# A change to a kernel

A Trainium2 kernel in raw Bass. Each change is traced through the code before it is run; then its result is given, and at the end why.

## The inputs

From the reference program:

~~~python
D_MODEL = 1024
BATCH = 1
SEQ = 256
DEPTH = 1
D_MIX = D_MODEL
D_CONF = D_MIX // 4
D_ATT = D_MIX // 4
D_SC = D_MIX // 4
D_POOL = D_MIX - D_CONF - D_ATT - D_SC
HEAD_DIM = 64
N_ATT_HEADS = D_ATT // HEAD_DIM
CONF_KERNEL = 31
SC_KERNEL = 3
POOL_WINDOWS = (2, 4, 8, 16)
N_POOL_GROUPS = len(POOL_WINDOWS)
POOL_GROUP_DIM = D_POOL // N_POOL_GROUPS
D_FF = 4 * D_MODEL
D_PLE = 256
Q_BLOCK = 128
EPS = 1e-6
SPLITS = (2 * D_CONF, D_ATT, D_ATT, D_ATT, N_ATT_HEADS, D_SC, D_SC, D_SC, D_POOL)
D_IN = sum(SPLITS)
SPLIT_IDX = tuple(int(s) for s in np.cumsum(SPLITS)[:-1])
DEPTH_2 = 2
N_EVEN = (DEPTH_2 + 1) // 2
N_ODD = DEPTH_2 // 2
ROPE_THETA = 10000.0
MLA_HEADS = 8
MLA_Q_LORA = 384
MLA_KV_LORA = 256
MLA_NOPE = 64
MLA_ROPE = 32
MLA_V = 64
DIFF_HEADS = 4
DIFF_HD = 64
DIFF_V = 2 * DIFF_HD
A_IN = MLA_Q_LORA + MLA_KV_LORA + MLA_ROPE + 2 * DIFF_HEADS * 2 * DIFF_HD + DIFF_HEADS * DIFF_V
A_MIX = MLA_HEADS * MLA_V + DIFF_HEADS * DIFF_V
SSM_HEADS = 8
def setup_inputs(seed=0):
    out = dict(first_inputs(seed))
    for name, value in second_inputs(seed + 1).items():
        if name != "x":
            out[name + "_2"] = value
    return out
def setup_inputs(seed=0):
    import zlib
    import numpy as np
    out = dict(_drawn_inputs(seed))
    spreads = {}
    factors = {'b_forget': 8.0,
     'conf_ln_g': 2.872,
     'conf_ln_b': 7.677,
     'pool_scale': 2.773,
     'g_ple_pre': 5.235,
     'a_q_norm_2': 8.0,
     'a_kv_norm_2': 8.0,
     'a_lq1_2': 5.757,
     'a_lk1_2': 200.0,
     'a_subln_2': 9.11,
     's_conv_b_2': 6.762,
     's_d_2': 200.0,
     's_norm_2': 39.65,
     'h_g_norm_2': 72.714,
     'h_lower_bound_2': 8.0,
     'norm_ffn_2': 5.936,
     'a_lq2_2': 5.433,
     'a_lk2_2': 4.901,
     's_dt_bias_2': 8.0,
     's_a_log_2': 8.0}
    for name, (base, spread) in spreads.items():
        noise = np.random.default_rng([zlib.crc32(name.encode()), seed]).standard_normal(out[name].shape)
        drawn = base * np.exp(spread * noise) if base else spread * noise
        out[name] = jnp.asarray(drawn.astype(out[name].dtype))
    for name, factor in factors.items():
        out[name] = (out[name] * factor).astype(out[name].dtype)
    return out
~~~

## The kernel

This version passes the check below. Parts that the changes do not touch are left out, as marked.

~~~python
from contextlib import ExitStack
import numpy as np
import concourse.bass as bass
from concourse import mybir
ALU = mybir.AluOpType
ACT = mybir.ActivationFunctionType
F32 = mybir.dt.float32
F32R = mybir.dt.float32r
BF16 = mybir.dt.bfloat16
I32 = mybir.dt.int32
AX = mybir.AxisListType.X
EPS = 1e-6
# ... lines 13 to 58 left out
    def up(self, name, *step):
        s, by = STEPS_OF.get(name, name), 16 if name.startswith("dma") else 1
        n = self.now.get(s, 0) + by
        self.now[s] = n
        assert self.value.setdefault((name, step), n) == n, (name, step)
        return self.semaphore(s), by
    def at(self, name, *step):
        return self.semaphore(STEPS_OF.get(name, name)), self.value[name, step] if self.filled else 1
# ... lines 67 to 74 left out
HALF = (slice(0, 512), slice(512, 1024))
def tokens(tb):
    return slice(128 * tb, 128 * tb + 128)
def program(nc, D, out):
    with ExitStack() as ctx:
# ... lines 80 to 87 left out
        up, at = tally.up, tally.at
        ps = [ctx.enter_context(nc.psum_tensor(f"ps{i}", [128, 512], F32)) for i in range(8)]
# ... lines 90 to 95 left out
        xf = sb("xf", [128, 8, 256])
        xhl = sb("xhl", [128, 8, 2, 256], F32R)
        xh, xl = (xhl[:, :, i, :] for i in range(2))
# ... lines 99 to 154 left out
        sc.at = 9088
# ... lines 156 to 226 left out
        S = {}
# ... lines 228 to 260 left out
        def halves_ready(i):
            return at("dve_lo", i)
# ... lines 263 to 276 left out
        ACC = {1: ((6, 0), (7, 2)), 2: ((6, 0), (3, 1)), 3: ((7, 2), (3, 1)), 4: ((4, 2), (7, 3)), 5: ((7, 1), (0, 2)),
# ... lines 278 to 303 left out
        def tensor(e):
            def mm(o, a, b, start, stop):
                return e.matmul(o, a, b, start=start, stop=stop, skip_group_check=True)
# ... lines 307 to 312 left out
            def weight(i):
                return [y.rearrange("p (k n) -> p k n", k=slots[i][1]) for y in (high_of(i), low_of(i))]
            def feat(i, o, between=None):
                wH, wL = weight(i)
                kt, nt = slots[i][1], slots[i][2] // 128
                e.wait_ge(*at("act_high", i))
                for t in range(nt):
# ... lines 320 to 323 left out
                    if t == 0:
                        e.wait_ge(*halves_ready(i))
# ... lines 326 to 329 left out
                d.then_inc(*up("pe_slot", i))
            def feat_parts(i, banks):
                wH, wL = weight(i)
                kt = slots[i][1]
                e.wait_ge(*at("act_high", i))
                for t in range(2):
# ... lines 336 to 338 left out
                    if t == 0:
                        e.wait_ge(*halves_ready(i))
                    for k in range(kt):
                        d = mm(ps[banks[t]][:, 0:256], wL[:, k, c], xh[:, k, :], False, k == kt - 1)
                d.then_inc(*up("pe_slot", i))
            def tok(i, outs, tb, k0=0, first=True, final=True, x=(xh, xl), x_low=None, free=()):
                wH, wL = weight(i)
                kt, s = slots[i][1], tokens(tb)
                if tb == 0:
                    e.wait_ge(*at("act_high", i))
# ... lines 349 to 358 left out
                if tb == 0:
                    e.wait_ge(*halves_ready(i))
# ... lines 361 to 363 left out
                if tb == 1:
                    d.then_inc(*up("pe_slot", i))
                return d
            def tok_pair(i, bank, tb, early=False, x_low=None, between=(None, None), singly=False):
# ... lines 368 to 371 left out
                if tb == 0:
                    e.wait_ge(*at("act_high", i))
                if early:
                    for j in (i, i + 1):
                        if j > i:
                            e.wait_ge(*at("act_high", j))
                        for k in range(8):
                            mm(o[:, place(i, j)], xh[:, k, s], weight(j)[0][:, k, :], j == i and k == 0, False)
                else:
                    if tb == 0:
                        e.wait_ge(*at("act_high", i + 1))
# ... lines 383 to 390 left out
                if singly:
                    e.wait_ge(*halves_ready(i))
                    for j in (i, i + 1):
                        for k in range(8):
                            if j > i and k in (0, 4):
                                e.wait_ge(*(halves_ready(j) if k else at("dve_lo_half", j)))
# ... lines 397 to 402 left out
                if tb == 0:
                    e.wait_ge(*halves_ready(i))
                    e.wait_ge(*halves_ready(i + 1))
                for k in range(8 - tb):
                    d = mm(both, xh[:, k, s], wL[:, k, :, :], False, k == 7)
                if tb == 1:
                    for j in (i, i + 1):
                        d = mm(o[:, place(i, j)], xh[:, 7, s], weight(j)[1][:, 7, :], False, True)
                        d.then_inc(*up("pe_slot", j))
# ... lines 412 to 421 left out
            def project(n, sl, i, tb, order, x_low=None, free=()):
                tok(sl[i], sums(n, tb), tb, 2 * i, i == order[0], False, x_low=x_low, free=free)
            def project_half(n, sl, i, tb, half, x_low=None, between=None):
                s, c, o = tokens(tb), HALF[half], ps[ACC[n][tb][half]][:, :]
                wH, wL = weight(sl[i])
                if (tb, half) == (0, 0):
                    e.wait_ge(*at("act_high", sl[i]))
                for k in range(2):
                    mm(o, xh[:, 2 * i + k, s], wH[:, k, c], False, False)
                if x_low:
                    e.wait_ge(*x_low)
                for k in range(2):
                    mm(o, xl[:, 2 * i + k, s], wH[:, k, c], False, False)
                if between:
                    between()
                if (tb, half) == (0, 0):
                    e.wait_ge(*halves_ready(sl[i]))
                for k in range(2):
                    d = mm(o, xh[:, 2 * i + k, s], wL[:, k, c], False, k == 1)
                d.then_inc(*(up("pe_slot", sl[i]) if (tb, half) == (1, 1) else up("pe_sums", n, tb, half)))
            def project_end(n, sl, tb, half, order, x_low=None, between=None):
                s, c, o = tokens(tb), HALF[half], ps[ACC[n][tb][half]][:, :]
                for i in order[2:]:
                    wH, wL = weight(sl[i])
                    if (tb, half) == (0, 0):
                        e.wait_ge(*at("act_high", sl[i]))
                    for x in (xh, xl):
                        if x is xl and i == order[2] and x_low:
# ... lines 450 to 452 left out
                        if between and i == order[2] and x is xh:
                            between()
                    if (n, i, tb) == (6, order[3], 0):
                        e.wait_ge(*(halves_ready(sl[i]) if half else at("dve_lo_half", sl[i])))
                    elif (tb, half) == (0, 0):
                        e.wait_ge(*halves_ready(sl[i]))
                    for k in range(2):
                        d = mm(o, xh[:, 2 * i + k, s], wL[:, k, c], False, i == order[3] and k == 1)
                    if (tb, half) == (1, 1):
                        d.then_inc(*up("pe_slot", sl[i]))
# ... lines 463 to 471 left out
            def first_mixer():
# ... lines 473 to 483 left out
                wH, wL = weight(S["a"])
                for n, (w, x) in enumerate(((wH, xh), (wH, xl), (wL, xh))):
                    for t in range(2):
                        if n == 0:
                            e.wait_ge(*(at("act_high", 0) if t else at("pool_first_high")))
                        elif n == 2:
                            e.wait_ge(*(halves_ready(S["a"]) if t else at("dve_first_low")))
# ... lines 491 to 495 left out
                d.then_inc(*up("pe_slot", S["a"]))
                feat(S["b"], ps[5])
                for n, (w, x) in enumerate(((wfr[0], xh), (wfr[0], xl), (wfr[1], xh))):
# ... lines 499 to 569 left out
                forget_turn(0)
                forget_turn(1)
                feat(S["sb"], ps[3])
                sl, order = S["out"], (3, 2, 1, 0)
                e.wait_ge(*at("act_forget_turned", 1))
                forget_logits(3)
                e.wait_ge(*at("dve_forget_max", 2, 1))
                forget_mix(0)
                e.wait_ge(*at("dve_forget_max", 1, 1))
# ... lines 579 to 615 stand in the diff
                project_half(1, sl, 0, 1, 0)
                norm_turn(1, 0)
                project_half(1, sl, 0, 1, 1)
            def ffn(l):
                ups, down, n, gated = UP[l], DOWN[l], len(DOWN[l]), l != "ff"
                head, s = HEADS[l], NORM[l]
                def head_pair(tb, c):
                    turning = lambda: norm_turn(s, 1)
                    d = tok_pair(ups[c][0] if gated else ups[2 * c][0], HEAD[l][tb][c], tb, (tb, c) == (0, 0),
# ... lines 625 to 637 left out
                def down_block(j, tb, halves=(0, 1)):
                    x = [y[:, j % 3, :].rearrange("p (k n) -> p k n", k=2) for y in (fh, fl)]
                    tok(down[j], [(ps[ACC[s_next][tb][c]][:, :], HALF[c]) for c in halves], tb, 0, j == 0, False, x)
                def down_end(tb, half):
                    for j in range(n - 3, n):
                        wH, wL = weight(down[j])
                        if (tb, half) == (0, 0):
                            e.wait_ge(*halves_ready(down[j]))
                            e.wait_ge(*at("dve_hidden_low", l, j))
                        for k in range(2):
                            c = slice(256 * k + 128 * tb, 256 * k + 128 * tb + 128)
                            d = mm3(ps[ACC[s_next][tb][half]][:, :], fh[:, j % 3, c], fl[:, j % 3, c], wH[:, k, HALF[half]],
                                    wL[:, k, HALF[half]], False, j == n - 1 and k == 1)
                        if (tb, half) == (1, 1):
                            d.then_inc(*up("pe_slot", down[j]))
                    if (tb, half) != (1, 1):
                        d.then_inc(*up("pe_sums", s_next, tb, half))
                def down_end_blocks():
                    for j in range(n - 3, n):
                        wH, wL = weight(down[j])
                        for half in range(2):
                            for k in range(2):
# ... lines 660 to 662 left out
                                d = mm3(ps[ACC[s_next][1][half]][:, :], fh[:, j % 3, c], fl[:, j % 3, c], wH[:, k, HALF[half]],
                                        wL[:, k, HALF[half]], False, j == n - 1 and k == 1)
                            if (j, half) == (n - 1, 0):
                                d.then_inc(*up("pe_sums", s_next, 1, 0))
                        d.then_inc(*up("pe_slot", down[j]))
# ... lines 668 to 725 left out
            def gate():
                bank, order = ((4, 5), (6, 0)), (0, 1, 2, 3)
                e.wait_ge(*at("dve_p_low"))
                d = tok(S["proj"], [(ps[bank[0][c]][:, :], HALF[c]) for c in range(2)], 0, x=phl)
                d.then_inc(*up("pe_proj"))
                norm_turn(2, 0)
                tok(S["proj"], [(ps[bank[1][c]][:, :], HALF[c]) for c in range(2)], 1, x=phl)
                e.wait_ge(*at("act_xh", 2, 0, 1))
                project(3, S["gate"], order[0], 0, order, free=(at("dve_xl", 2, 0, 0), at("dve_xl", 2, 0, 1)))
                for i in order[1:3]:
                    project(3, S["gate"], i, 0, order)
# ... lines 737 to 741 left out
                for i in order[:3]:
                    project(3, S["gate"], i, 1, order, at("dve_xl", 2, 1, 1) if i == order[0] else None)
# ... lines 744 to 760 left out
            def differential(tb, name, i, part):
                j, s, o = S[name][i], tokens(tb), ps[{"dq": (7, 2), "dk": (3, 1)}[name][tb]]
                w = weight(j)[part == 2]
                if tb == 0 and part == 0:
                    e.wait_ge(*at("act_high", j))
                elif tb == 0 and part == 2:
                    e.wait_ge(*halves_ready(j))
                for k in range(4):
                    d = mm(o[:, :], (xl if part == 1 else xh)[:, 4 * i + k, s], w[:, k, :], i == part == 0 and k == 0,
                           i == 1 and part == 2 and k == 3)
                if part == 2:
                    if tb == 1:
                        d.then_inc(*up("pe_slot", j))
# ... lines 774 to 800 left out
            def attention():
# ... lines 802 to 940 left out
                sl, order = S["aout"], (2, 3, 0, 1)
# ... lines 942 to 959 left out
            def recurrent():
# ... lines 961 to 1100 left out
                sl, order = S["sout"], (0, 1, 2, 3)
                e.wait_ge(*at("act_silu", 1))
                e.wait_ge(*at("act_part_high", 6, 0, 0))
# ... lines 1104 to 1106 left out
                e.wait_ge(*at("act_part_high", 6, 0, 1))
                project(6, sl, 0, 1, order, at("dve_mix3_low", 0, 1))
                e.wait_ge(*at("act_part_high", 6, 1, 0))
# ... lines 1110 to 1123 left out
        def scalar(e):
# ... lines 1125 to 1133 left out
            def highs(upto):
                while high[0] <= min(upto, len(slots) - 1):
                    i = high[0]
                    e.wait_ge(*at(f"dma_raw{i % NRAW}", i))
                    if i >= NW:
                        e.wait_ge(*at("pe_slot", i - NW))
                    e.activation(high_of(i), raw_of(i), ACT.Copy).then_inc(*up("act_high", i))
                    high[0] += 1
            def norm_high(n, tb):
                for c in range(2):
# ... lines 1144 to 1149 left out
                    e.activation(xh[:, 4 * c:4 * c + 4, tokens(tb)], x, ACT.Copy).then_inc(*up("act_xh", n, tb, c))
            def part_high(t0, t1, tb, step):
                e.activation(xh[:, t0:t1, tokens(tb)], xf[:, t0:t1, tokens(tb)], ACT.Copy).then_inc(*up("act_part_high", *step))
            def norm_squares(n, tb):
                for c in range(2):
# ... lines 1155 to 1158 left out
                    square(("norm", n, tb, c), h[:, tb, HALF[c]], st[:, 3 * tb + c:3 * tb + c + 1], 1.0 / 32)
            def post_squares(n, tb):
                for c in range(2):
                    if n < 3:
                        e.wait_ge(*sums_ready(n, tb, c))
                        src = ps[ACC[n][tb][c]][:, :]
                    else:
                        e.wait_ge(*at("dve_embed", tb, c))
                        src = e0[:, tb, HALF[c]]
# ... lines 1168 to 1188 left out
            def first_mixer():
# ... lines 1190 to 1192 left out
                e.activation(hs[:, 1, HALF[0]], h[:, 1, HALF[0]], ACT.Identity, scale=st[:, 5:6]).then_inc(*up("act_hs", 0))
# ... lines 1194 to 1197 left out
                e.activation(y, x, ACT.Copy).then_inc(*up("act_high", 0))
# ... lines 1199 to 1202 left out
                e.activation(wfz[0], wfg, ACT.Copy).then_inc(*up("act_forget_high"))
# ... lines 1204 to 1206 left out
                for i, (o, c) in enumerate(((idb, C_ID), (mtb, C_MT))):
                    e.activation(o[:, :], C(c), ACT.Copy).then_inc(*up("act_masks", i))
                e.wait_ge(*at("pe_slot", S["b"]))
# ... lines 1210 to 1219 left out
                e.wait_ge(*at("pe_slot", S["q"]))
                for i in range(2):
                    r = slice(64 * i, 64 * i + 64)
                    e.activation(qm.rearrange("p (t i) n -> p t i n", i=2)[r, :, i, :],
                                 ps[7][r, :].rearrange("p (t n) -> p t n", t=2), ACT.Copy, scale=0.125).then_inc(*up("act_q", i))
                taps(10, 12)
                e.wait_ge(*at("pe_slot", S["k"]))
                for i in range(2):
                    r = slice(64 * i, 64 * i + 64)
                    e.activation(kx.rearrange("p (t i) n -> p t i n", i=2)[r, :, i, :],
                                 ps[0][r, :].rearrange("p (t n) -> p t n", t=2), ACT.Copy).then_inc(*up("act_k", i))
                highs(7)
                e.wait_ge(*at("pe_slot", S["p"]))
                for tb in range(2):
                    d = e.activation(vs[:, tb, :], ps[1 + tb][:, place(S["v"], S["v"])], ACT.Copy)
                d.then_inc(*up("act_v"))
                taps(12, 14)
                e.wait_ge(*at("pe_slot", S["p"]))
                for tb in range(2):
                    d = e.activation(pv[:, tb, :], ps[1 + tb][:, place(S["v"], S["p"])], ACT.Copy)
# ... lines 1240 to 1242 left out
                e.wait_ge(*at("pe_slot", S["h"]))
                e.activation(hsb, ps[3][:, :], ACT.Copy).then_inc(*up("act_short_h"))
                highs(9)
                for t in range(2):
                    e.wait_ge(*at("pe_band", t))
                    for i in range(2):
                        r = slice(64 * i, 64 * i + 64)
                        e.activation(dT[r, t, :], ps[(5, 4)[t]][r, 256 * i:256 * i + 256], ACT.Copy).then_inc(
# ... lines 1251 to 1257 left out
                def forget_turned(i):
# ... lines 1259 to 1261 left out
                    e.activation(PTf[:, i % 3, :], ps[(4, 5, 5, 4)[i]][:, 0:384], ACT.Copy).then_inc(*up("act_forget_turned", i))
                def forget_out(i):
                    r = slice(64 * (i % 2), 64 * (i % 2) + 64)
                    e.wait_ge(*at("pe_forget_mixed", i))
                    e.activation(xf[r, 2 + i // 2, :], ps[(1, 3, 5, 1)[i]][r, 0:256], ACT.Copy).then_inc(
# ... lines 1267 to 1279 left out
                for t in range(2):
                    e.activation(xf[:, 6 + t, :], ps[2][:, 256 * t:256 * t + 256], ACT.Identity, scale=P("pool_scale", t)).then_inc(
# ... lines 1282 to 1289 left out
                e.wait_ge(*at("pe_slot", S["sb"]))
                e.wait_ge(*at("act_pool_out", 1))
                for tb in range(2):
                    part_high(6, 8, tb, (1, 3, tb))
# ... lines 1294 to 1297 left out
                for tb in range(2):
                    part_high(4, 6, tb, (1, 2, tb))
# ... lines 1300 to 1304 left out
                forget_turned(2)
                forget_turned(3)
                e.wait_ge(*at("dve_conf_normed"))
                for t in range(2):
                    e.activation(csq[:, t, :], cacc[:, t, :], ACT.Silu, scale=P("ln_g", t), bias=P("ln_b", t)).then_inc(
                        *up("act_conf_silu", t))
                forget_out(2)
                forget_out(3)
                e.wait_ge(*at("act_forget_out", 3))
# ... lines 1314 to 1324 stand in the diff
                highs(UP["ff"][1][0])
                norm_high(1, 0)
                highs(UP["ff"][2][0])
                post_squares(1, 1)
                highs(UP["ff"][3][0])
                norm_squares(1, 1)
            def ffn(l):
                ups, down, n, gated = UP[l], DOWN[l], len(DOWN[l]), l != "ff"
                head, s = HEADS[l], NORM[l]
                def head_block(tb):
                    e.wait_ge(*(at("pe_slot", ups[head - 1][-1]) if tb else at("pe_head", l)))
# ... lines 1336 to 1341 left out
                def head_turned(tb, t0, m, b):
                    e.wait_ge(*at("pe_head_turned", l, tb, t0))
                    e.activation(f6[:, t0 % 6:t0 % 6 + m, tokens(tb)], ps[b][:, 0:128 * m].rearrange("p (k n) -> p k n", k=m),
                                 ACT.Copy).then_inc(*up("act_head_high", l, tb, t0))
# ... lines 1346 to 1359 left out
                else:
# ... lines 1361 to 1364 left out
                    e.wait_ge(*at("pe_slot", down[0]))
                    head_turned(0, 6, 2, 7)
                    head_turned(1, 6, 2, 2)
                for j in range(head, n):
# ... lines 1369 to 1376 left out
                    if j >= 3:
                        e.wait_ge(*at("pe_slot", down[j - 3]))
                    e.activation(fh[:, j % 3, :], fb[:, j % 2, :], ACT.Copy).then_inc(*up("act_hidden_high", l, j))
                    if l == "ff" and j == n - 4:
                        e.wait_ge(*at("dma_pT"))
                        e.activation(phl[0][:, :, :], pT, ACT.Copy).then_inc(*up("act_p_high"))
                highs(down[n - 1] + 1)
            def gate():
                def embed(tb):
                    e.wait_ge(*(at("pe_slot", S["proj"]) if tb else at("pe_proj")))
                    for c in range(2):
                        e.activation(e0[:, tb, HALF[c]], ps[((4, 5), (6, 0))[tb][c]][:, :], ACT.Copy).then_inc(
                            *up("act_embed", tb, c))
                def sigmoids(tb):
                    for c in range(2):
                        e.wait_ge(*sums_ready(3, tb, c))
                        e.activation(sgm[:, tb, HALF[c]], ps[ACC[3][tb][c]][:, :], ACT.Sigmoid).then_inc(*up("act_gate", tb, c))
# ... lines 1394 to 1414 left out
            def attention():
# ... lines 1416 to 1418 left out
                for j in range(2):
                    for tb in range(2):
                        s, v = tokens(tb), ps[((3, 7), (1, 2))[j][tb]][:, :].rearrange("p (k n) -> p k n", k=4)
                        e.wait_ge(*at("pe_roped", j, tb))
                        if j == 0:
                            for i in range(2):
                                r = slice(64 * i, 64 * i + 64)
                                e.activation(dqm.rearrange("p (k i) n -> p k i n", i=2)[r, :, i, s], v[r], ACT.Copy,
                                             scale=0.125).then_inc(*up("act_dq", tb, i))
                        else:
                            e.activation(dkT[:, :, s], v, ACT.Copy).then_inc(*up("act_dk", tb))
# ... lines 1430 to 1432 left out
                e.wait_ge(*at("pe_slot", S["lat"][3]))
                for tb in range(2):
                    for c in range(2):
                        e.activation(lat[:, tb, 336 * c:336 * c + 336], ps[((4, 5), (6, 0))[tb][c]][:, 0:336], ACT.Copy).then_inc(
# ... lines 1437 to 1447 left out
                def map_turned(i):
# ... lines 1449 to 1457 left out
                    e.activation(o, ps[TURN_BANK[i]][:, 0:384], ACT.Copy).then_inc(*up("act_map_turned", i))
                def map_out(i):
# ... lines 1460 to 1467 left out
                    elif i % 2:
                        e.activation(xh[:, (i - 8) // 2, :], o[:, 0:256], ACT.Copy).then_inc(*up("act_mix_high", (i - 8) // 2))
                def map_back(i):
                    e.wait_ge(*at("pe_back", i))
                    e.activation(xh[:, 4 + i // 2, :], ps[BACK_BANK][:, 0:256], ACT.Identity, scale=P("subln")).then_inc(
# ... lines 1473 to 1475 left out
                e.wait_ge(*at("pe_slot", S["dv"][0]))
                for tb in range(2):
                    e.wait_ge(*at("dve_latent_x", tb, 0))
                    part_high(0, 3, tb, ("latent", 0, tb))
                tick(1, do)
                e.wait_ge(*at("pe_slot", S["dv"][1]))
                for tb in range(2):
                    e.activation(dvs[:, tb, :], ps[(3, 1)[tb]][:, :], ACT.Copy).then_inc(*up("act_dv", tb))
# ... lines 1484 to 1489 left out
                for i in range(2):
                    e.wait_ge(*at("pe_slot", S["uq"][i]))
                    e.wait_ge(*at("pe_latent_turned", 1, 1))
                    e.wait_ge(*at("dve_rope_read", "k", 1))
                    for tb in range(2):
                        v = ps[((7, 5), (6, 3))[tb][i]][:, 0:384].rearrange("p (a b) -> p a b", a=4)
                        o = qf[:, tb, 384 * i:384 * i + 384].rearrange("p (a b) -> p a b", a=4)
                        e.activation(o[:, :, 0:64], v[:, :, 0:64], ACT.Copy).then_inc(*up("act_q_latent", i, tb))
# ... lines 1498 to 1500 left out
                e.wait_ge(*at("pe_slot", S["ukv"]))
                for tb in range(2):
                    kv = kf[:, tb, :].rearrange("p (a b) -> p a b", a=8)
                    e.activation(kv[:, :, 0:64], ps[(7, 6)[tb]][:, :].rearrange("p (a b) -> p a b", a=8), ACT.Copy).then_inc(
# ... lines 1505 to 1507 left out
                    e.activation(vm[:, tb, :, :].rearrange("p j (b n) -> p j b n", b=3)[:, :, 0:3:2, :],
                                 ps[(4, 5)[tb]][:, :].rearrange("p (j b n) -> p j b n", j=4, b=2), ACT.Copy).then_inc(
                        *up("act_v_latent", tb))
                tick(6, do)
                for c in range(2):
                    for j, o in enumerate((qT, kT2)):
                        for tb in range(2):
                            e.wait_ge(*at("pe_qk_turned", j, tb, c))
                            e.activation(o[0:96, 4 * c:4 * c + 4, tokens(tb)],
                                         ps[((0, 7), (4, 6))[tb][j]][0:96, :].rearrange("p (k n) -> p k n", k=4),
                                         ACT.Copy, scale=1.0 if j else 96.0 ** -0.5).then_inc(*up("act_qk_turned", j, tb, c))
# ... lines 1519 to 1542 left out
            def recurrent():
# ... lines 1544 to 1549 left out
                e.activation(wdt_h[:, 0:64], wdt, ACT.Copy).then_inc(*up("act_dt_high"))
                def z_silu(tb):
                    e.wait_ge(*(at("pe_slot", S["z"][1]) if tb else at("pe_wide", "z")))
                    e.activation(sz[:, tb, :], ps[(3, 4)[tb]][:, :], ACT.Silu).then_inc(*up("act_z", tb))
                def hi_copy(tb):
                    e.wait_ge(*(at("pe_slot", S["hi"][1]) if tb else at("pe_wide", "hi")))
                    e.activation(hiv[:, tb, :], ps[(7, 1)[tb]][:, :], ACT.Copy).then_inc(*up("act_hi", tb))
# ... lines 1557 to 1566 left out
                for i in range(2):
                    v = ps[3 + i][:, :].rearrange("p (t n) -> p t n", t=2)
                    e.wait_ge(*at("pe_slot", S["hf"][i]))
# ... lines 1570 to 1578 left out
                for i in range(4):
                    e.wait_ge(*at("pe_slot", S["xbc"][i]))
                    e.activation(xf[:, 2 * i:2 * i + 2, :], ps[XBC_BANK[i]][:, :].rearrange("p (t n) -> p t n", t=2),
                                 ACT.Copy).then_inc(*up("act_xbc", i))
                    highs(S["xbc"][i] + 4)
                    if i == 1:
                        e.wait_ge(*at("pool_seg_rest"))
                        for n, x in enumerate((middle, rest)):
                            e.activation(T3[32 + 32 * n:40 + 32 * n, :], x[R, :], ACT.Copy).then_inc(*up("act_seg_rows", n))
# ... lines 1588 to 1590 left out
                def queries(i):
                    e.wait_ge(*at("pe_slot", S["hq"][i]))
# ... lines 1593 to 1606 left out
                for tb in range(2):
                    e.wait_ge(*at("pe_xs", tb))
                    e.activation(xs[:, tb, :], ps[(7, 1)[tb]][:, :], ACT.Copy).then_inc(*up("act_xs", tb))
# ... lines 1610 to 1617 left out
                e.activation(ST2, ps[7][:, :].rearrange("p (h n) -> p h n", h=4), ACT.Copy).then_inc(*up("act_between"))
# ... lines 1619 to 1650 left out
                for tb in range(2):
                    e.wait_ge(*(at("pe_slot", S["hg"][1]) if tb else at("pe_hg")))
# ... lines 1653 to 1682 left out
            for tb in range(2):
# ... lines 1684 to 1686 left out
                e.activation(hs[:, tb, HALF[1]], hs[:, tb, HALF[1]], ACT.Identity, scale=st[:, 3 * tb + 2:3 * tb + 3]).then_inc(
                    *up("act_out", tb))
                e.wait_ge(*at("act_out", tb))
                e.dma_start(out[tokens(tb), HALF[1]], hs[:, tb, HALF[1]]).then_inc(*up("dma_out_1", tb))
        def vector(e):
            low = [0]
            def lows(upto):
                while low[0] <= min(upto, len(slots) - 1):
                    i = low[0]
                    e.wait_ge(*at("act_high", i))
                    e.tensor_tensor(low_of(i), raw_of(i), high_of(i).bitcast(F32), ALU.subtract).then_inc(*up("dve_lo", i))
                    low[0] += 1
            def low_half(i, half, columns=False):
                n = slots[i][1] * slots[i][2] // 2
                assert i == low[0]
                if half == 0:
                    e.wait_ge(*at("act_high", i))
# ... lines 1704 to 1742 left out
            def norm_low(n, tb):
                for c in range(2):
# ... lines 1745 to 1747 left out
                    e.tensor_tensor(xl[:, t, s], x, xh[:, t, s].bitcast(F32), ALU.subtract).then_inc(*up("dve_xl", n, tb, c))
            def post_rows(n, tb, between=None):
                if n == 3:
                    for c in range(2):
                        e.wait_ge(*at("act_gate", tb, c))
                        e.tensor_tensor(e0[:, tb, HALF[c]], e0[:, tb, HALF[c]], sgm[:, tb, HALF[c]], ALU.mult).then_inc(
# ... lines 1754 to 1762 left out
                for c in range(2):
                    x = e0[:, tb, HALF[c]] if n == 3 else ps[ACC[n][tb][c]][:, :]
                    e.tensor_tensor(hs[:, tb, HALF[c]], x, ROW[n][:, HALF[c]], ALU.mult).then_inc(*up("dve_post", n, tb, c))
                e.wait_ge(*at("pool_rstd", "post", n, tb))
                for c in range(2):
                    e.wait_ge(*at("dve_post", n, tb, c))
                    e.scalar_tensor_tensor(h[:, tb, HALF[c]], hs[:, tb, HALF[c]], r, h[:, tb, HALF[c]], ALU.mult,
                                           ALU.add).then_inc(*up("dve_h", n, tb, c))
            def residual(n, tb):
                for c in range(2):
                    e.wait_ge(*sums_ready(n, tb, c))
                    e.tensor_tensor(h[:, tb, HALF[c]], h[:, tb, HALF[c]], ps[ACC[n][tb][c]][:, :], ALU.add).then_inc(
                        *up("dve_h", n, tb, c))
            def softplus(who, x, a, u, w, l, between=None):
# ... lines 1777 to 1781 left out
                e.tensor_tensor(a, u, a, ALU.subtract).then_inc(*up("dve_softplus", who, "lost"))
# ... lines 1783 to 1797 left out
            def first_mixer():
# ... lines 1799 to 1826 left out
                def taps_sum():
                    e.wait_ge(*at("dve_tap", TAPS - 1))
                    e.tensor_tensor(cacc[:, 0, :], cacc[:, 0, :], codd, ALU.add).then_inc(*up("dve_tap", TAPS))
# ... lines 1830 to 1833 left out
                e.tensor_scalar(hs[:, 1, HALF[1]], h[:, 1, HALF[1]], st[:, 5:6], None, ALU.mult).then_inc(*up("dve_hs", 0, 1, 1))
# ... lines 1835 to 1837 left out
                for t in range(2):
                    x, y, z = (z.rearrange("p (k n) -> p k n", k=8)[:, :, 128 * t:128 * t + 128]
                               for z in (raw_of(0), high_of(0), low_of(0)))
                    e.wait_ge(*(at("act_high", 0) if t else at("pool_first_high")))
                    e.tensor_tensor(z, x, y.bitcast(F32), ALU.subtract).then_inc(*(up("dve_lo", 0) if t else up("dve_first_low")))
# ... lines 1843 to 1846 left out
                e.tensor_tensor(wfz[1], wfg, wfz[0].bitcast(F32), ALU.subtract).then_inc(*up("dve_forget_low"))
# ... lines 1848 to 1887 left out
                def mix_low(i):
                    t0 = {3: 6, 2: 4, 0: 0, 1: 2}[i]
                    for tb in range(2):
                        e.wait_ge(*at("act_part_high", 1, i, tb))
                        low_part(t0, t0 + 2, tb).then_inc(*up("dve_mix_low", i, tb))
# ... lines 1893 to 1905 left out
                lows(9)
                e.wait_ge(*at("act_short_h"))
                e.wait_ge(*at("pe_slot", S["c"]))
                e.tensor_tensor(cpad[:, :, 2:258], ps[0][:, :].rearrange("p (t n) -> p t n", t=2),
                                hsb.rearrange("p (t n) -> p t n", t=2), ALU.mult).then_inc(*up("dve_short_in"))
                taps(19, 21, 26, 28)
                forget_max(2)
                taps(21, 25, 28, TAPS)
                own_sum()
# ... lines 1915 to 1924 stand in the diff
                e.wait_ge(*at("pe_slot", S["sb"]))
                e.wait_ge(*at("dve_short_tap", 1, 2))
                e.tensor_tensor(xf[:, 4:6, :], ps[3][:, :].rearrange("p (t n) -> p t n", t=2), scv, ALU.mult).then_inc(
                    *up("dve_short_out"))
                forget_max(3)
                e.wait_ge(*at("pe_conf_mean"))
                e.tensor_tensor(cacc, cacc, ps[4][:, 0:256].unsqueeze(1).to_broadcast([128, 2, 256]), ALU.subtract).then_inc(
                    *up("dve_conf_centred"))
                e.wait_ge(*at("dve_conf_centred"))
                e.tensor_tensor(csq, cacc, cacc, ALU.mult).then_inc(*up("dve_conf_square"))
                forget_inverse(3)
                mix_low(2)
                lows(10)
                e.wait_ge(*at("act_conf_std"))
                e.reciprocal(sg[:, 0:256], sg[:, 0:256]).then_inc(*up("dve_conf_rstd"))
                e.wait_ge(*at("dve_conf_rstd"))
                e.tensor_tensor(cacc, cacc, sg[:, 0:256].unsqueeze(1).to_broadcast([128, 2, 256]), ALU.mult).then_inc(
                    *up("dve_conf_normed"))
# ... lines 1943 to 1949 stand in the diff
                norm_low(1, 0)
                lows(UP["ff"][1][0])
                post_rows(1, 1)
                lows(UP["ff"][2][0])
                norm_rows(1, 1)
                for half in range(2):
                    low_half(UP["ff"][3][0], half)
            def ffn(l):
# ... lines 1958 to 1973 left out
                def head_turned(tb, t0, m, b):
                    s = tokens(tb)
                    e.wait_ge(*at("act_head_high", l, tb, t0))
                    e.tensor_tensor(l6[:, t0 % 6:t0 % 6 + m, s], ps[b][:, 0:128 * m].rearrange("p (k n) -> p k n", k=m),
                                    f6[:, t0 % 6:t0 % 6 + m, s].bitcast(F32), ALU.subtract).then_inc(
                        *up("dve_head_low", l, tb, t0))
                def add_parts(j, which, x, banks):
                    e.wait_ge(*at("pe_slot", ups[j][which]))
# ... lines 1982 to 2006 left out
                for j in range(head, n):
# ... lines 2008 to 2026 left out
                    e.tensor_tensor(fl[:, j % 3, :], fb[:, j % 2, :], fh[:, j % 3, :].bitcast(F32), ALU.subtract).then_inc(
                        *up("dve_hidden_low", l, j))
                    if l == "ff" and j == n - 4:
                        e.wait_ge(*at("act_p_high"))
                        e.tensor_tensor(phl[1][:, :, :], pT, phl[0][:, :, :].bitcast(F32), ALU.subtract).then_inc(
# ... lines 2032 to 2056 left out
            def attention():
                ropes = []
                def rope(key, dst, src, tb, nh, half, a):
# ... lines 2060 to 2072 left out
                    e.tensor_tensor(dst[:, :, 0:half], u[0], u[1], ALU.subtract)
# ... lines 2074 to 2076 left out
                for tb in range(2):
                    for j, n in enumerate(("dq", "dk")):
                        e.wait_ge(*(at("pe_slot", S[n][1]) if tb else at("pe_wide", n)))
# ... lines 2080 to 2103 left out
                def lambda_weights():
                    e.wait_ge(*at("act_lambda"))
                    e.tensor_tensor(st[:, 52:53], st[:, 50:51], st[:, 51:52], ALU.subtract).then_inc(
# ... lines 2107 to 2158 left out
                def back_low(i):
                    j = 4 + i // 2
                    e.wait_ge(*at("act_mix_high", j))
                    e.scalar_tensor_tensor(xl[:, j, :], ps[BACK_BANK][:, 0:256], P("subln"), xh[:, j, :].bitcast(F32),
                                           ALU.mult, ALU.subtract).then_inc(*up("dve_mix2_low", j))
                def latent_low(i):
                    j = (i - 8) // 2
                    if i % 2:
                        e.wait_ge(*at("act_mix_high", j))
                        e.tensor_tensor(xl[:, j, :], ps[MIX_BANK[i]][:, 0:256], xh[:, j, :].bitcast(F32), ALU.subtract).then_inc(
# ... lines 2169 to 2177 left out
                for tb in range(2):
                    e.wait_ge(*at("act_part_high", "latent", 0, tb))
# ... lines 2180 to 2187 left out
                for tb in range(2):
                    e.wait_ge(*at("act_part_high", "latent", 1, tb))
# ... lines 2190 to 2223 left out
            def between():
                e.tensor_tensor(st[:, 12:16], P("lb1", 0, 4), P("lb0", 0, 4), ALU.subtract).then_inc(*up("dve_bound"))
# ... lines 2226 to 2234 left out
            def recurrent():
# ... lines 2236 to 2238 left out
                e.tensor_tensor(wdt_l[:, 0:64], wdt, wdt_h[:, 0:64].bitcast(F32), ALU.subtract).then_inc(*up("dve_dt_low"))
# ... lines 2240 to 2460 left out
        def gpsimd(e):
# ... lines 2462 to 2556 left out
            def part(n):
                m = 128 if n == 0 else LEVELS[n - 1]
                g3, d3 = (x.rearrange("p (b m) -> p b m", m=2 * m) for x in (G.rearrange("p a b -> p (a b)"), Dd[:, n % 3, :]))
                ref = g3[:, :, m - 1:m].to_broadcast([128, 1024 // (2 * m), m])
                if n >= 3:
                    e.wait_ge(*at("dve_weighed", n - 2))
                e.tensor_tensor(d3[:, :, 0:m], ref, g3[:, :, 0:m], ALU.subtract)
                e.tensor_tensor(d3[:, :, m:2 * m], g3[:, :, m:2 * m], ref, ALU.subtract).then_inc(*up("pool_parted", n))
# ... lines 2565 to 2624 left out
    for dim, at in ((32, 0), (64, 32)):
        inv = (f(1) / np.power(f(10000.0), np.arange(0, dim, 2, dtype=f) / f(dim))).astype(f)
        ang = (pos[:, None] * inv[None, :]).astype(f)
        for tb in range(2):
# ... lines 2629 to 2696 left out
~~~

## The check

Each version is built for the chip and then run in the instruction-level simulator with its race detector on. The run must end, and the outputs must be finite and agree with the reference within bounds. A version can fail by a data race, a semaphore race, a deadlock, NaN or inf, wrong values, a read of memory that it has not written, or a refusal by the build. The simulator fills memory that was never written with NaN and refuses most reads of bytes that still belong to an earlier tile.

## Change 1, to the kernel above

~~~diff
--- before.py
+++ after.py
@@ -579,37 +579,44 @@
                 e.wait_ge(*at("dve_short_in"))
                 e.wait_ge(*at("act_part_high", 1, 3, 0))
                 project(1, sl, 3, 0, order, at("dve_mix_low", 3, 0))
+                def part(i, tb, x, w, first=False):
+                    for c in range(2):
+                        for k in range(2):
+                            d = mm(ps[ACC[1][tb][c]][:, :], x[:, 2 * i + k, tokens(tb)], weight(sl[i])[w][:, k, HALF[c]],
+                                   first and k == 0, False)
+                    return d
+                e.wait_ge(*at("dve_mix_low", 3, 1))
+                part(3, 1, xh, 0, True)
+                part(3, 1, xl, 0)
                 conformer_mean()
-                e.wait_ge(*at("dve_mix_low", 3, 1))
-                project(1, sl, 3, 1, order)
+                part(3, 1, xh, 1).then_inc(*up("pe_slot", sl[3]))
                 e.wait_ge(*at("dve_short_out"))
                 forget_mix(1)
+                e.wait_ge(*at("act_part_high", 1, 2, 0))
+                e.wait_ge(*at("act_high", sl[2]))
+                part(2, 0, xh, 0)
                 conformer_variance()
                 e.wait_ge(*at("dve_forget_max", 3, 1))
                 forget_turn(2)
+                e.wait_ge(*at("act_part_high", 1, 2, 1))
+                part(2, 1, xh, 0)
+                e.wait_ge(*at("dve_mix_low", 2, 0))
+                part(2, 0, xl, 0)
                 forget_turn(3)
-                e.wait_ge(*at("act_part_high", 1, 2, 0))
-                project(1, sl, 2, 0, order, at("dve_mix_low", 2, 0))
+                e.wait_ge(*at("dve_mix_low", 2, 1))
+                part(2, 1, xl, 0)
+                e.wait_ge(*halves_ready(sl[2]))
+                part(2, 0, xh, 1)
                 forget_mix(2)
                 e.wait_ge(*at("act_conf_std"))
                 forget_mix(3)
-                for c in range(2):
-                    for k in range(2):
-                        mm(ps[ACC[1][1][c]][:, :], xh[:, 4 + k, tokens(1)], weight(sl[2])[0][:, k, HALF[c]], False, False)
                 conformer_out()
+                part(2, 1, xh, 1).then_inc(*up("pe_slot", sl[2]))
                 e.wait_ge(*at("act_part_high", 1, 1, 0))
                 project(1, sl, 1, 0, order, at("dve_mix_low", 1, 0))
                 e.wait_ge(*at("act_part_high", 1, 0, 0))
                 for half in range(2):
                     project_half(1, sl, 0, 0, half, at("dve_mix_low", 0, 0))
-                e.wait_ge(*at("dve_mix_low", 2, 1))
-                for c in range(2):
-                    for k in range(2):
-                        mm(ps[ACC[1][1][c]][:, :], xl[:, 4 + k, tokens(1)], weight(sl[2])[0][:, k, HALF[c]], False, False)
-                for c in range(2):
-                    for k in range(2):
-                        d = mm(ps[ACC[1][1][c]][:, :], xh[:, 4 + k, tokens(1)], weight(sl[2])[1][:, k, HALF[c]], False, False)
-                d.then_inc(*up("pe_slot", sl[2]))
                 e.wait_ge(*at("dve_mix_low", 1, 1))
                 project(1, sl, 1, 1, order)
                 e.wait_ge(*at("dve_mix_low", 0, 1))
@@ -1314,11 +1321,9 @@
                 for tb in range(2):
                     part_high(2, 4, tb, (1, 1, tb))
                 e.wait_ge(*at("pe_conf_out"))
-                e.activation(xf[:, 0:2, :], ps[3][:, :].rearrange("p (t n) -> p t n", t=2), ACT.Copy).then_inc(
-                    *up("act_conf_out"))
-                e.wait_ge(*at("act_conf_out"))
-                for tb in range(2):
-                    part_high(0, 2, tb, (1, 0, tb))
+                for tb in range(2):
+                    e.activation(xh[:, 0:2, tokens(tb)], ps[3][:, :].rearrange("p (t n) -> p t n", t=2)[:, :, tokens(tb)],
+                                 ACT.Copy).then_inc(*up("act_part_high", 1, 0, tb))
                 highs(13)
                 post_squares(1, 0)
                 norm_squares(1, 0)
@@ -1915,10 +1920,9 @@
                 forget_inverse(2)
                 mix_low(3)
                 taps(25, TAPS)
+                taps_sum()
                 for k in (1, 2):
                     for t in range(2):
-                        if (k, t) == (1, 1):
-                            taps_sum()
                         e.wait_ge(*(at("act_short_tap", t) if k == 1 else at("dve_short_tap", t, k - 1)))
                         e.scalar_tensor_tensor(scv[:, t, :], cpad[:, t, k:k + 256], P("sc", 3 * t + k), scv[:, t, :], ALU.mult,
                                                ALU.add).then_inc(*up("dve_short_tap", t, k))
@@ -1943,7 +1947,11 @@
                 lows(11)
                 mix_low(1)
                 lows(12)
-                mix_low(0)
+                for tb in range(2):
+                    s = tokens(tb)
+                    e.wait_ge(*at("act_part_high", 1, 0, tb))
+                    e.tensor_tensor(xl[:, 0:2, s], ps[3][:, :].rearrange("p (t n) -> p t n", t=2)[:, :, s],
+                                    xh[:, 0:2, s].bitcast(F32), ALU.subtract).then_inc(*up("dve_mix_low", 0, tb))
                 lows(13)
                 post_rows(1, 0)
                 norm_rows(1, 0)
~~~

### Trace

1. The diff, hunk by hunk.
 - PE hunk: adds `part(i, tb, x, w, first)`, which writes `ps[ACC[1][tb][c]]`. `ACC[1]` is ((6,0),(7,2)), so tb 0 uses banks 6 and 0, and tb 1 uses banks 7 and 2. `project(1, sl, 3, 1)` and `project(1, sl, 2, 0)`, and the three loops for (2,1), become calls placed between conformer and forget work. The `pe_slot` increments of `sl[3]` and `sl[2]` move.
 - ACT hunk: drops the `xf[:, 0:2]` copy and `act_conf_out`, and writes `xh[:, 0:2]` from bank 3 directly.
 - DVE hunk one: `taps_sum()` moves ahead of the short taps.
 - DVE hunk two: `mix_low(0)` becomes subtractions that read bank 3.

2. Is every product term still present once? A block needs x-high·w-high, x-low·w-high and x-high·w-low. `weight` returns [high, low], so w 0 is high.
 - (3,1): `part(3,1,xh,0,True)`, `part(3,1,xl,0)`, `part(3,1,xh,1)`.
 - (2,0): xh,0, then xl,0, then xh,1.
 - (2,1): xh,0, then xl,0, then xh,1 after `conformer_out()`.
 Each has three terms. The k slices are 2i and 2i+1: 6, 7 for i = 3 and 4, 5 for i = 2. Blocks 1 and 0 keep their calls.

3. Start flags. With `first` true, c = 0, k = 0 starts bank 7, and c = 1, k = 0 starts bank 2. Both k = 1 matmuls accumulate. Bank 7's bits are cleared once, as are bank 2's, and no later part has `first`. For tb 0, `project(1, sl, 3, 0)` starts banks 6 and 0. The PSUM page says first_mm clears a whole bank over the written quadrants; no other printed group writes banks 6, 0, 7 or 2 in this stretch. Printed neighbours are 4 and 5 (turns), 1, 3, 5, 1 (mixes), 4 (mean) and 3 (conformer out).

4. Are banks 7 and 2 free earlier? Bank 2 was read by `xf[:, 6 + t, :]` with `pool_scale`. ACT waits `act_pool_out` 1 before `part_high(6, 8, tb, ...)`, `mix_low(3)` waits those, and PE waits `dve_mix_low` (3,1). That closes bank 2. Bank 7's read for `qm` was long before on the same ACT queue, hence also covered, and PE waits `dve_forget_max` (1,1) as well before `part(3,1,xh,0,True)`. On DVE, only taps lie between `mix_low(3)` and the `taps_sum()` that `conformer_mean` needs; the printed `taps_sum()` uses SBUF operands.

5. Operand readiness on PE.
 - xh 6:8, tb 1: ordered through `dve_mix_low` (3,1), since DVE waited for that part_high.
 - wL of `sl[3]`: `tok` with tb 0 already waited `halves_ready`.
 - xh 4:6, tb 0: `act_part_high` (1,2,0), with weights by `act_high` of `sl[2]`.
 - xh 4:6, tb 1: `act_part_high` (1,2,1).
 - xl, tb 0 and 1: `dve_mix_low` (2,0) and (2,1), both before use.
 - wL of `sl[2]`: `halves_ready(sl[2])` precedes `part(2,0,xh,1)`, and `part(2,1,xh,1)` follows it.

6. Does an earlier wait close a cycle? PE now waits `act_part_high` (1,2,0) before `conformer_variance()`. On ACT, `part_high(4, 6...)` precedes `forget_turned(2)`; the conformer deviation is in omitted lines. It depends on `dve_short_out`, which DVE issues before it waits `pe_conf_mean`. PE has issued the mean already. No cycle appears there.

7. `act_high` of `sl[2]` before `conformer_variance()`: where is that copy issued? The `lows` calls suggest `sl[2]` is slot 10. DVE does `lows(10)` before `act_conf_std`, and ACT waits `dve_conf_normed` directly after `forget_turned(3)`. So in the passing code act_high 10 must come before `forget_turned(2)`. If it stood after the deviation copy inside lines 1300 to 1304, PE and ACT would wait on each other. Those lines are left out, so this stays a small residual risk.

8. `dve_mix_low` (2,0) now precedes `forget_turn(3)`. DVE reaches it after `forget_inverse(3)`. If that needs the row sums of block 3, it needs ACT's exponentials, which turn 3 also needs and which therefore precede `forget_turned(2)` and `forget_turned(3)` on ACT. `conformer_variance()` precedes this wait, so a deviation copy ahead of them is fed. Then `halves_ready(sl[2])` is `dve_lo`, issued right after `mix_low(2)` and before DVE waits `act_conf_std`. No cycle is visible.

9. Slot semaphores. `pe_slot` increments go in order `sl[3]`, `sl[2]`, `sl[1]`, `sl[0]`, as before, and `up` counts at issue. The TensorE page says matmuls complete in program order, so putting the increment on the last matmul of each slot is sound: `part(2,1,xh,1)` is the last reader of `sl[2]`, and `part(3,1,xh,1)` of `sl[3]`.

10. `taps_sum()` waits `at("dve_tap", TAPS - 1)` itself, so being next to `taps(25, TAPS)` leaves no same-engine read unguarded in its printed part. The short taps keep their own waits for (k,t) = (1,0), (1,1), (2,0), (2,1).

11. New ACT reads: `ps[3]` as t, n, sliced to 128 tokens, [128,2,128], matches `xh[:, 0:2, tokens(tb)]`. They follow `pe_conf_out`. The old readers of xh 0:2 on PE are the input projections, earlier than that increment. `xf[:, 0:2]` loses its writer; its printed readers, `part_high(0, 2)` and `mix_low(0)`, go too. A left-out wait on `act_conf_out` cannot be excluded; none is printed.

12. New DVE subtraction: one PSUM input and one SBUF input, which the PSUM page allows, with output in `xl`. It waits `act_part_high` (1,0,tb), so xh is written. Value: sum minus rounded sum, as before without the copy.

13. Who overwrites bank 3 next? After `conformer_out()` PE writes 7/2, then 6/0, and waits `dve_mix_low` (0,1) before `project_half(1, sl, 0, 1, 0)` and `norm_turn(1, 0)`. The DVE reads are complete by then, so no write races them.

14. Bank collision on 3: after tb 0's increment, ACT starts tb 1's read while DVE starts tb 0's read, in the same bank and quadrants. The PSUM page says even read against read raises `PSUM_COLLISION` on the chip. Nothing printed orders these two. The check, however, is the simulator with a race detector, and two reads do not conflict in data. Whether the detector counts such a pair is not stated, so it is the largest doubt.

15. Weighing. Terms, flags, weights and slot counts all agree, and bank reuse is closed by `dve_mix_low` (0,1). Remaining risks, in order: the read/read overlap on bank 3 (B), then a cycle through the unseen place of act_high 10 (D). The riskiest new access is DVE's read of `ps[3]`; its data are ordered by `e.wait_ge(*at("act_part_high", 1, 0, tb))` after `pe_conf_out`. The forecast is a pass, with moderate confidence.

Verdict before the run: it passes the check (chance of passing: 71 in 100).

### Result

The version failed with a data race.

~~~text
PsumBankConflict: PSUM bank conflict (core 0): DVE READ(ps3) and the earlier Activation READ(ps3) both use PSUM bank 3, partitions 0-31, and nothing orders them: the earlier instruction is Activation instruction #99 and engine DVE is only synchronized with Activation instructions through #98.
Prior Instruction I-6211 : ACT Activation out=[dt.float32r@xhl_set+128:[[4096, 128], [512, 2], [1, 128]]] in=[dt.float32@ps3_set+128:[[512, 128], [256, 2], [1, 128]], 0, 1, 0] func=ActivationFunctionType.Copy  update:S[act_part_high]++1
Current Instruction I-7625 : DVE TensorTensor wait:S[act_part_high]>=7 out=[dt.float32r@xhl_set+256:[[4096, 128], [512, 2], [1, 128]]] in=[dt.float32@ps3_set:[[512, 128], [256, 2], [1, 128]], dt.float32@xhl_set:[[4096, 128], [512, 2], [1, 128]]] op=AluOpType.subtract  update:S[dve_first]++1
~~~

## Trying a fix

Step 14 found this fault. The prior ACT copy, #99, reads `ps3_set+128`, the half of tb 1; the DVE subtraction reads `ps3_set` for tb 0 after `S[act_part_high]>=7`, which covers ACT only through #98. DVE must wait for both copies: count 8.

~~~diff
--- before.py
+++ after.py
@@ -1950,5 +1950,5 @@
                 for tb in range(2):
                     s = tokens(tb)
-                    e.wait_ge(*at("act_part_high", 1, 0, tb))
+                    e.wait_ge(*at("act_part_high", 1, 0, 1))
                     e.tensor_tensor(xl[:, 0:2, s], ps[3][:, :].rearrange("p (t n) -> p t n", t=2)[:, :, s],
                                     xh[:, 0:2, s].bitcast(F32), ALU.subtract).then_inc(*up("dve_mix_low", 0, tb))
~~~

With the wait on (1, 0, 1), both ACT reads of bank 3 end before either DVE read starts. ACT's second copy waits on nothing from DVE, so no cycle arises. No semaphore count changes, and `dve_mix_low` (0, 1) still guards PE's reuse of the bank. The remaining risk is a second fault further on, hidden by the first, in the reordered blocks or in left-out lines; it seems small. Chance of passing: 88 in 100.

The patched version passed the check.

The run confirms that waiting for count (1, 0, 1) clears the conflict, and that no second fault in the reordered blocks trips the check; the patched version was not run on a chip. The patch cures the fault. It gives up the overlap of DVE's tb 0 subtraction with ACT's tb 1 copy. The wait stays inside the loop, so its second pass adds nothing.

## Why change 1 failed

The deciding rule is the PSUM page's: two engines may not access one bank and 32-partition quadrant at once, reads against reads included. Before the change, ACT alone among the printed readers took the result from bank 3, into `xf[:, 0:2, :]`, and `mix_low(0)` has no printed read of that bank. On a chip an actual overlap raises `PSUM_COLLISION`, and colliding readers mostly get wrong data. This kernel on a chip: not run.

The trace in hindsight. Step 14 found the exact pair, then set it aside: "two reads do not conflict in data. Whether the detector counts such a pair is not stated". The check's text does not name bank conflicts, but the PSUM page that the step cites includes reads against reads, and the result shows that the detector enforces this and that the run counts it as a data race. The tb 0 wait, which covers one of ACT's two copies, decided the case before the run. Step 15 ranked the overlap first among the risks and still forecast a pass.

Step 13 looked only at who overwrites bank 3 and so did not cover this pair. The possible cycle of step 7 did not occur in the patched version.

To carry over. When a change gives a second engine an access to a PSUM bank, check that each of its accesses is ordered, before or after, against each access of the other engine to that bank and quadrant, reads included; a wait that covers only one token slice does not order the accesses to another slice in the same bank.
